# A change to a kernel

A Trainium2 kernel in raw Bass. Each change is traced through the code before it is run; then its result is given, and at the end why.

## The inputs

From the reference program:

~~~python
D_MODEL = 1024
BATCH = 1
SEQ = 512
DEPTH = 1
D_FF = 2816
D_PLE = 256
D_GMLP = D_MODEL
N_SGU_GROUPS = 4
CHUNK = 128
D_POOL = D_MODEL
POOL_WINDOWS = (2, 4, 8, 16)
N_POOL_GROUPS = len(POOL_WINDOWS)
D_IN = 2 * D_GMLP + D_POOL + 2 * D_MODEL
EPS = 1e-6
PLE_DIM = 256
D_MIX = D_MODEL
HEAD_DIM = 64
RMS_EPS = 1e-6
CONV_W = D_MIX // 4
CONV_K = 3
NSA_HEADS = 6
NSA_KV_HEADS = 2
NSA_GROUP = NSA_HEADS // NSA_KV_HEADS
NSA_W = NSA_HEADS * HEAD_DIM
NSA_KV_W = NSA_KV_HEADS * HEAD_DIM
CMP_BLOCK = 32
CMP_STRIDE = 16
SLC_BLOCK = 64
SLC_TOPK = 16
WIN = 512
Q_BLOCK = 128
FORCE_SCORE = 1e4
DIL_PAIRS = ((128, 1), (512, 4), (2048, 16))
DIL_HEADS_PER_PAIR = 2
DIL_HEADS = DIL_HEADS_PER_PAIR * len(DIL_PAIRS)
DIL_W = DIL_HEADS * HEAD_DIM
DIL_BLOCK = 128
IN_SIZES = ((CONV_W,) * 4
            + (NSA_W,) + (NSA_KV_W,) * 6
            + (NSA_HEADS * 3, NSA_W)
            + (DIL_W,) * 4)
D_IN_2 = sum(IN_SIZES)
_drawn_inputs = setup_inputs
def setup_inputs(seed=0):
    out = dict(first_inputs(seed))
    for name, value in second_inputs(seed + 1).items():
        if name != "x":
            out[name + "_2"] = value
    return out
def setup_inputs(seed=0):
    import zlib
    import numpy as np
    out = dict(_drawn_inputs(seed))
    spreads = {}
    factors = {'ffn1_pre_g': 4.346,
     'ffn1_post_g': 6.114,
     'mix_pre_g': 3.965,
     'sgu_norm_g': 23.774,
     'sgu_b': 8.0,
     'pool_scale': 6.094,
     'mix_post_g': 4.649,
     'ffn2_pre_g': 7.28,
     'ffn2_post_g': 8.0,
     'ple_pre_g': 8.0,
     'ple_post_g': 5.193,
     'norm_mix_2': 3.697,
     'conv_b_2': 34.098,
     'cmp_pe_2': 3.257,
     'p_2': 4.297,
     'w_ple_gate_2': 6.116,
     'w_ple_proj_2': 4.275}
    for name, (base, spread) in spreads.items():
        noise = np.random.default_rng([zlib.crc32(name.encode()), seed]).standard_normal(out[name].shape)
        drawn = base * np.exp(spread * noise) if base else spread * noise
        out[name] = __import__('jax').numpy.asarray(drawn.astype(out[name].dtype))
    for name, factor in factors.items():
        out[name] = (out[name] * factor).astype(out[name].dtype)
    return out
~~~

## The kernel

This version passes the check below. Parts that the changes do not touch are left out, as marked.

~~~python
from contextlib import ExitStack
import concourse.bass as bass
from concourse import mybir
F32 = mybir.dt.float32
F32R = mybir.dt.float32r
BF16 = mybir.dt.bfloat16
ALU = mybir.AluOpType
ACT = mybir.ActivationFunctionType
AX = mybir.AxisListType.X
T = 512
D = 1024
FF = 2816
KD = D // 128
NEG = -1.0e30
EPS = 1e-6
NRAW = 3
NSPLIT = 3
AHEAD = 2
COLS = [("ffn1_pre_g", 8), ("ffn1_post_g", 8), ("mix_pre_g", 8), ("sgu_norm_g", 8), ("pool_scale", 8),
        ("mix_post_g", 8), ("ffn2_pre_g", 8), ("ffn2_post_g", 8), ("ple_pre_g", 8), ("ple_post_g", 8),
        ("norm_mix_2", 8), ("norm_final_2", 8), ("conv_w_2", 6), ("conv_b_2", 2)]
class Queue:
    def __init__(self, sem):
        self.sem, self.count, self.items, self.met = sem, 0, [], {}
    def put(self, make, *after, inc=True):
        waits = []
        for tok in flat(after):
            key = tok[0].name
            if self.met.get(key, 0) < tok[1]:
                self.met[key] = tok[1]
                waits.append(tok)
        self.items.append((waits, make, self.sem if inc else None))
        if inc:
            self.count += 1
            return (self.sem, self.count)
        return None
    def run(self, eng):
        for waits, make, sem in self.items:
            for s, v in waits:
                eng.wait_ge(s, v)
            ins = make(eng)
            if sem is not None:
                ins.then_inc(sem, 1)
def flat(toks):
    for t in toks:
        if t is None:
            continue
        if isinstance(t, list):
            yield from flat(t)
        else:
            yield t
def now(*toks):
    last = {}
    for s, v in flat(toks):
        if s.name not in last or last[s.name][1] < v:
            last[s.name] = (s, v)
    return list(last.values())
class Ring:
    def __init__(self, aps):
        self.aps, self.free, self.at = aps, [[] for _ in aps], 0
    def take(self):
        i = self.at % len(self.aps)
        self.at += 1
        return i, self.aps[i], self.free[i]
class Operand:
    def __init__(self, hi, lo, first=0):
        self.hi, self.lo, self.first = hi, lo, first
        n = hi.shape[1]
        self.ready = [[] for _ in range(n)]
        self.early = [[] for _ in range(n)]
        self.war = [[] for _ in range(n)]
def two_blocks(nc, a, out):
    ctx = ExitStack()
    with ctx:
        def sem(name):
            return ctx.enter_context(nc.semaphore(name))
        base, top = 16512, 229344
        place = {"at": base}
        def at(name, shape, dt, offset):
            return nc.alloc_sbuf_tensor_at(name, shape, dt, offset=offset)
        def sb(name, shape, dt):
            n = 1
            for s in shape[1:]:
                n *= s
            n *= 2 if dt == BF16 else 4
            o = place["at"]
            place["at"] = o + (n + 31) // 32 * 32
            assert place["at"] <= top, (name, place["at"] - top)
            return at(name, shape, dt, o), o
# ... lines 90 to 96 left out
        f, f_o = sb("f", [128, KD, T], F32)
        raw, _ = sb("raw", [128, NRAW, 1024], F32)
        whi, _ = sb("whi", [128, NSPLIT, 1024], F32R)
        wlo, _ = sb("wlo", [128, NSPLIT, 1024], F32R)
# ... lines 101 to 158 left out
        G = [ctx.enter_context(nc.psum_tensor(f"G{i}", [128, T], F32)) for i in range(4)]
        X = [ctx.enter_context(nc.psum_tensor(f"X{i}", [128, T], F32)) for i in range(4)]
        gfree = [[] for _ in range(4)]
        xfree = [[] for _ in range(4)]
        pe, dve, sca, pool, sp = (Queue(sem(n)) for n in ("s_pe", "s_dve", "s_act", "s_pool", "s_sp"))
        raw_sem = [sem(f"s_raw{i}") for i in range(NRAW)]
        s_out = sem("s_out")
        n_sem = [0]
        def load(q, dst, src, *after):
            n_sem[0] += 1
            s = sem(f"s_ld{n_sem[0]}")
            q.put(lambda e: e.dma_start(dst, src).then_inc(s, 16), *after, inc=False)
            return (s, 16)
        def mm(o, lhs, rhs, start, stop, *after, inc=False):
            return pe.put(lambda e: e.matmul(o, lhs, rhs, start=start, stop=stop), *after, inc=inc)
        def tr(o, i, idn, *after, inc=False):
            return pe.put(lambda e: e.transpose(o, i, idn), *after, inc=inc)
        def act(o, i, fn, *after, **kw):
            return sca.put(lambda e: e.activation(o, i, fn, **kw), *after)
        def copy(q, o, i, *after):
            if q is sca:
                return act(o, i, ACT.Copy, *after)
            return q.put(lambda e: e.tensor_copy(o, i), *after)
        def tt(q, o, i0, i1, op, *after):
            return q.put(lambda e: e.tensor_tensor(o, i0, i1, op), *after)
        def stt(o, i0, s, i1, op0, op1, *after):
            return dve.put(lambda e: e.scalar_tensor_tensor(o, i0, s, i1, op0, op1), *after)
        def ts(q, o, i, s1, s2, op0, op1, *after):
            if s2 is None:
                return q.put(lambda e: e.tensor_scalar(o, i, s1, None, op0), *after)
            return q.put(lambda e: e.tensor_scalar(o, i, s1, s2, op0, op1), *after)
        def red(o, i, op, *after, **kw):
            return dve.put(lambda e: e.tensor_reduce(o, i, AX, op, **kw), *after)
        def rec(o, i, *after):
            return dve.put(lambda e: e.reciprocal(o, i), *after)
# ... lines 194 to 196 left out
        units = []
        split_done, pe_done = [], []
        sent = [0]
        raw_count = [0] * NRAW
        raw_tok = []
        def add_units(pieces_of, nk, wid):
            first = len(units)
            for k0 in range(0, nk, 2):
                units.append((pieces_of(k0, min(2, nk - k0)), min(2, nk - k0), wid))
            return (first, nk, wid)
        def plain(w, parts, row0=0):
            def pieces(k0, n):
                o, got = 0, []
                for c0, c1 in parts:
                    src = w[row0 + k0 * 128:row0 + (k0 + n) * 128, c0:c1].rearrange("(k p) c -> p k c", p=128)
                    got.append((0, 128, 0, n, o, c1 - c0, src))
                    o += c1 - c0
                return got
            return pieces
        def send(j):
            pieces, nk, wid = units[j]
            s = j % NRAW
            after = split_done[j - NRAW] if j >= NRAW else []
            v = raw[:, s, 0:nk * wid].rearrange("p (k c) -> p k c", k=nk)
            for p0, p1, k0, n, o, c, src in pieces:
                dst = v[p0:p1, k0:k0 + n, o:o + c] if o is not None else c(v[p0:p1, k0])
                sp.put(lambda e, dst=dst, src=src: e.dma_start(dst, src).then_inc(raw_sem[s], 16), after, inc=False)
                raw_count[s] += 16
            raw_tok.append((raw_sem[s], raw_count[s]))
        def split(j):
            pieces, nk, wid = units[j]
            n = nk * wid
            r, d = j % NRAW, j % NSPLIT
            used = pe_done[j - NSPLIT] if j >= NSPLIT else None
            hi = act(whi[:, d, 0:n], raw[:, r, 0:n], ACT.Copy, raw_tok[j], used)
            split_done.append([hi])
            lows.append((j, wlo[:, d, 0:n], raw[:, r, 0:n], whi[:, d, 0:n].bitcast(F32), [hi, raw_tok[j], used]))
        lows = []
        def low_parts():
            while lows:
                j, o, w, hi, after = lows.pop(0)
                split_done[j].append(tt(dve, o, w, hi, ALU.subtract, after))
        reach = [0]
        def ahead(n):
            low_parts()
            while len(split_done) <= min(n + reach[0], len(units) - 1):
                while sent[0] <= min(len(split_done) + NRAW - 1, len(units) - 1):
                    low_parts()
                    send(sent[0])
                    sent[0] += 1
                split(len(split_done))
        background = []
        def pump():
            while background:
                try:
                    next(background[0])
                    return
                except StopIteration:
                    background.pop(0)
        def drain_background():
            while background:
                pump()
        def gemm(group, x, tiles, by_token=False, order=None, pumps=(), hooks=None, ks=None):
            first, nk, wid = group
            done = [None] * tiles
            order = order or list(range(tiles))
            for u in range(0, nk, 2):
                n = first + u // 2
                ahead(n)
                if lows and lows[0][0] <= n:
                    low_parts()
                d = n % NSPLIT
                kn = min(2, nk - u)
                tok = None
                for ti, m in enumerate(order):
                    for kk in range(kn):
                        k = ks[u + kk] if ks else u + kk
                        wv = [w[:, d, kk * wid:(kk + 1) * wid] for w in (whi, wlo)]
                        xv = [v[:, x.first + k, :] for v in (x.hi, x.lo)]
                        for wi, xi in ((0, 0), (1, 0), (0, 1)):
                            if by_token:
                                o, lhs, rhs = G[m][:, 0:wid], xv[xi][:, m * 128:(m + 1) * 128], wv[wi]
                            else:
                                lhs = wv[wi][:, m * 128:(m + 1) * 128]
                                o, rhs = G[m][:, :], xv[xi]
                            s, e = u + kk == 0 and wi + xi == 0, u + kk == nk - 1 and xi == 1
                            inc = (kk == kn - 1 and xi == 1) and (u + kk == nk - 1 or ti == tiles - 1)
                            tok = mm(o, lhs, rhs, s, e, split_done[n], (x.ready if xi else x.early)[x.first + k],
                                     gfree[m] if s else None, inc=inc)
                            if e:
                                done[m] = tok
                    low_parts()
                    if ti in pumps:
                        pump()
                    if hooks and (u, ti) in hooks:
                        hooks[u, ti]()
                pe_done.append(tok)
            for k in range(nk):
                x.war[x.first + k] = [pe_done[-1]]
            return done
        at_bank = [0]
        def gemm_tile(n):
            b = at_bank[0] % 2
            at_bank[0] += 1
            ahead(n)
            d = n % NSPLIT
            for k in range(KD):
                for wi, xi in ((0, 0), (1, 0), (0, 1)):
                    w, x = (whi, wlo)[wi][:, d, k * 128:(k + 1) * 128], (XO.hi, XO.lo)[xi][:, k, :]
                    s, e = k == 0 and wi + xi == 0, k == KD - 1 and xi == 1
                    t = mm(G[b][:, :], w, x, s, e, split_done[n], (XO.ready if xi else XO.early)[k], gfree[b] if s else None, inc=e)
                if k % 2:
                    pump()
                if k == 3:
                    low_parts()
            pe_done.append(t)
            for k in range(KD):
                XO.war[k] = [t]
            return b, t
        def split_tile(i, t, tok, x, k):
            hi = act(x.hi[:, k, :], t, ACT.Copy, tok, x.war[k])
            lo = tt(dve, x.lo[:, k, :], t, x.hi[:, k, :].bitcast(F32), ALU.subtract, hi, x.war[k])
            x.early[k], x.ready[k] = [hi], [hi, lo]
            if i is not None:
                tmps.free[i] = [lo]
        XO, AO, BO = Operand(xh, xl), Operand(ah, al), Operand(bh, bl)
        PO = Operand(bh, bl, 4)
        A = a
        plan = {}
        def ffn_units(name, wg, wu, wd):
            for hf, (g0, g1) in enumerate(((0, 6), (6, 11))):
                for g in range(g0, g1):
                    c = g * 256
                    def pieces(k0, n, c=c):
                        return [(0, 128, 0, n, o, 256,
                                 w[k0 * 128:(k0 + n) * 128, c:c + 256].rearrange("(k p) c -> p k c", p=128))
                                for o, w in ((0, wg), (256, wu))]
                    plan[name, "gu", g] = add_units(pieces, KD, 512)
                for c in range(2):
                    plan[name, "dn", hf, c] = add_units(plain(wd, [(c * 512, c * 512 + 512)], g0 * 256),
                                                        2 * (g1 - g0), 512)
        def two(name, w, nk, c0=0):
            for c in range(2):
                plan[name, c] = add_units(plain(w, [(c0 + c * 512, c0 + c * 512 + 512)]), nk, 512)
        def inter(names):
            for c in range(2):
                for name, w, nk, c0 in names:
                    plan[name, c] = add_units(plain(w, [(c0 + c * 512, c0 + c * 512 + 512)]), nk, 512)
        ffn_units("ffn1", A["ffn1_w_gate"][0], A["ffn1_w_up"][0], A["ffn1_w_down"][0])
        win = A["w_in"][0]
        two("v", win, KD, D)
        two("u", win, KD, 0)
        two("c", win, KD, 2 * D)
        inter([("ga", win, KD, 3 * D), ("oa", A["w_out_a"][0], KD, 0)])
        inter([("gb", win, KD, 4 * D), ("ob", A["w_out_b"][0], KD, 0)])
        two("wo", A["w_o"][0], KD)
        ffn_units("ffn2", A["ffn2_w_gate"][0], A["ffn2_w_up"][0], A["ffn2_w_down"][0])
        for name, c in (("pp", 0), ("pg", 0), ("pg", 1), ("pp", 1)):
            w, nk = (A["ple_w_proj"][0], 2) if name == "pp" else (A["ple_w_gate"][0], KD)
            plan[name, c] = add_units(plain(w, [(c * 512, c * 512 + 512)]), nk, 512)
        w2 = A["w_in_2"][0]
        for name, parts in (("dq", [(2578, 2962)]), ("dk", [(2962, 3346)]), ("dv", [(3346, 3730)]),
                            ("vg", [(1792, 1920), (2048, 2194)])):
            plan[name] = add_units(plain(w2, parts), KD, sum(c1 - c0 for c0, c1 in parts))
        def column(*parts):
            o, got = 0, []
            for c0, c1 in parts:
                got.append((0, 128, 0, KD, o, c1 - c0, w2[:, c0:c1].rearrange("(k p) c -> p k c", p=128)))
                o += c1 - c0
            units.append((got, KD, 128))
            return len(units) - 1
        def pair_column(c0, r_):
            return column(*[(c0 + 192 * g + 64 * r_, c0 + 192 * g + 64 * r_ + 64) for g in range(2)])
        tiles_in = [(("q", r_), pair_column(1024, r_)) for r_ in range(3)]
        tiles_in += [(("kv", n), column((c, c + 128))) for n, c in enumerate((1408, 1536, 1664, 1920))]
        tiles_in += [(("nz", r_), pair_column(2194, r_)) for r_ in range(3)]
        tiles_in += [((n, m), column((c + 128 * m, c + 128 * m + 128))) for n, c in (("b", 0), ("c", 256))
                     for m in range(2)]
        tiles_in += [((n, m), column((c + 128 * m, c + 128 * m + 128))) for m in range(2)
                     for n, c in (("h", 512), ("z", 768))]
        tiles_in += [(("dz", m), column((3730 + 128 * m, 3858 + 128 * m))) for m in range(3)]
        wout2 = A["w_out_2"][0]
        out2_k = [0, 1, 2, 3, 5, 6, 7, 4]
        def wout_pieces(c0):
            def rows(p0, p1, k, r0):
                return (p0, p1, k, 1, 0, 512, wout2[r0:r0 + p1 - p0, c0:c0 + 512].rearrange("p (k c) -> p k c", k=1))
            def pieces(k0, n):
                got = []
                for i, k in enumerate(out2_k[k0:k0 + n]):
                    if 2 <= k < 5:
                        got += [rows(64 * g, 64 * g + 64, i, 256 + 192 * g + 64 * (k - 2)) for g in range(2)]
                    else:
                        got.append(rows(0, 128, i, k * 128))
                return got
            return pieces
        for c in range(2):
            plan["out2", c] = add_units(wout_pieces(c * 512), KD, 512)
        inter([("pg2", A["w_ple_gate_2"][0], KD, 0), ("pp2", A["w_ple_proj_2"][0], 2, 0)])
        xrow = f[:, :, :].rearrange("p k t -> p (k t)").rearrange("p (i c) -> p i c", i=4)
        grow = tmp_t[0:8, 3, 0:128]
        g_tok = load(sp, grow, A["ffn1_pre_g"][0].rearrange("(a c) -> a c", c=128))
        x_tok = []
        for n in range(4):
            x_tok.append(load(sp, xrow[:, :, n * 256:(n + 1) * 256],
                              A["x"][0].rearrange("(i p) c -> p i c", p=128)[:, :, n * 256:(n + 1) * 256]))
            if n < 3:
                send(n)
                sent[0] += 1
        colat, r = {}, 0
        for name, n in COLS:
            colat[name] = r
            r += n
        def col(name, m):
            return cols[:, colat[name] + m:colat[name] + m + 1]
        k1 = pool.put(lambda e: e.memset(ident[:, :], 0.0))
        k_id = pool.put(lambda e: e.affine_select(out=ident[:, :], in_=ident[:, :], compare_op=ALU.not_equal, fill=1.0,
                                                  base=0, pattern=[[-1, 128]], channel_multiplier=1), k1)
        k_ones = pool.put(lambda e: e.memset(ones[:, :], 1.0))
        k_eps = pool.put(lambda e: e.memset(eps[:, :], EPS))
        k_g = tr(X[2][:, 0:8], grow, ident[0:8, 0:8], g_tok, k_id, inc=True)
        k_cols = copy(dve, cols[:, 0:8], X[2][:, 0:8], k_g)
        xfree[2] = [k_cols]
        tmps.free[3] = [k_g]
        def lo(k):
            XO.ready[k] = [stt(XO.lo[:, k, :], h[:, k, :], col("ffn1_pre_g", k), XO.hi[:, k, :].bitcast(F32), ALU.mult,
                               ALU.subtract, XO.early[k])]
        h_tok = [None] * KD
        f_tok = [None] * KD
        def turn(k):
            b = k % 2
            for i in range(4):
                t = tr(X[b][:, i * 128:(i + 1) * 128], xrow[:, i, k * 128:(k + 1) * 128], ident[:, :],
                       x_tok[k // 2], k_id, xfree[b], inc=(i == 3))
            h_tok[k] = copy(dve, h[:, k, :], X[b][:, :], t)
            xfree[b] = [h_tok[k]]
            XO.early[k] = [act(XO.hi[:, k, :], h[:, k, :], ACT.Copy, h_tok[k], k_cols, scale=col("ffn1_pre_g", k))]
            f_tok[:] = [[t] for _ in range(KD)]
        for k in range(4):
            turn(k)
            if k:
                lo(k - 1)
            if k == 1:
                split(0)
            if k == 2:
                low_parts()
        lo(3)
        hs = [h[:, m, :] for m in range(KD)]
        fs = [f[:, m, :] for m in range(KD)]
        def sqrt_soon():
            act(lnr[:, 0:1], eps[:, 0:1], ACT.Sqrt, k_eps)
        class Sums:
            def __init__(self):
                self.first, self.acc, self.k_acc = True, None, None
            def gather(self, tile, tok):
                if self.acc is None:
                    self.ai, self.acc, fr = acts.take()
                    self.k_acc = act(self.acc, tile, ACT.Square, tok, fr)
                    return
                i, s, fr = sqs.take()
                k = act(s, tile, ACT.Square, tok, fr)
                self.k_acc = tt(pool, self.acc, self.acc, s, ALU.add, k, self.k_acc)
                sqs.free[i] = [self.k_acc]
            def gathered(self, last=False):
                acts.free[self.ai] = [self.total(self.acc, self.k_acc, last)]
            def add(self, tile, tok, last=False, ring=sqs):
                i, s, fr = ring.take()
                ring.free[i] = [self.total(s, act(s, tile, ACT.Square, tok, fr), last)]
            def total(self, s, k, last):
                for i in range(4):
                    self.t = mm(X[0][:, i:i + 1], s[:, i * 128:(i + 1) * 128], ones[:, 0:1], self.first and i == 0,
                                last and i == 3, k, k_ones, xfree[0] if self.first else None, inc=(i == 3))
                self.first = False
                return self.t
            def factor(self):
                k = act(rtok[:, :], X[0][:, 0:4], ACT.Sqrt, self.t, k_eps, rtok_free[0], bias=eps[:, 0:1],
                        scale=1.0 / D)
                xfree[0] = [k]
                self.rt = rec(rtok[:, :], rtok[:, :], k)
                rtok_free[0] = [self.rt]
            def diagonal(self):
                self.si, self.s, fr = sqs.take()
                self.dg = []
                for i in range(4):
                    o, r = self.s[:, i * 128:(i + 1) * 128], rtok[:, i:i + 1]
                    if i % 2:
                        self.dg.append(act(o, ident[:, :], ACT.Copy, self.rt, fr, scale=r))
                    else:
                        self.dg.append(ts(dve, o, ident[:, :], r, None, ALU.mult, None, self.rt, fr))
                rtok_free[0] = now(self.dg)
            def spread(self):
                for i in range(4):
                    t = mm(X[1][:, i * 128:(i + 1) * 128], ones[:, :], self.s[:, i * 128:(i + 1) * 128], True, True,
                           self.dg[i], xfree[1], inc=(i == 3))
                sqs.free[self.si] = [t]
                return t
        rtok_free = [None]
        class Stats(Sums):
            def tile(self, m):
                self.gather(hs[m], h_tok[m])
            def hooks(self):
                def last():
                    self.gathered(True)
                    self.factor()
                    self.diagonal()
                def end():
                    t = self.spread()
                    self.k = copy(dve, rpre[:, :], X[1][:, :], t)
                    xfree[1] = [self.k]
                return {(6, 0): last, (6, 2): end}
        def operand_hi(m, gain, tok):
            XO.early[m] = [act(XO.hi[:, m, :], hs[m], ACT.Copy, tok, k_cols, XO.war[m], scale=gain)]
        def operand_lo(m, gain):
            k = stt(XO.lo[:, m, :], hs[m], gain, XO.hi[:, m, :].bitcast(F32), ALU.mult, ALU.subtract, XO.early[m],
                    XO.war[m])
            XO.ready[m] = [k]
        class First(Stats):
            def pair(self, k):
                turn(k)
                split(len(split_done))
                turn(k + 1)
                lo(k)
                low_parts()
                lo(k + 1)
            def all(self):
                self.pair(6)
                reach[0] = AHEAD
                for m in range(KD):
                    self.tile(m)
            def hooks(self):
                return {(0, 2): lambda: self.pair(4), (2, 1): self.all, **Stats.hooks(self)}
        class Post(Sums):
            def __init__(self):
                Sums.__init__(self)
                self.toks = [None] * KD
                self.between = lambda: None
                self.k = None
            def tile(self, j, tok):
                self.toks[j] = tok
                if j < 4:
                    self.gather(fs[j], tok)
                else:
                    self.add(fs[j], tok, j == KD - 1, sqs if j < 6 else acts)
            def hooks(self):
                return {(6, 0): self.gathered}
            def factors(self):
                self.factor()
                self.diagonal()
            def along(self):
                self.k = self.spread()
            def end(self, gain, then):
                if self.k is None:
                    self.factors()
                    self.along()
                k = self.k
                st = Stats()
                for m in range(KD):
                    s = stt(fs[m], fs[m], gain(m), X[1][:, :], ALU.mult, ALU.mult, k, self.toks[m], k_half)
                    h_tok[m] = tt(dve, hs[m], hs[m], fs[m], ALU.add, s, h_tok[m])
                    f_tok[m] = [h_tok[m]]
                    operand_hi(m, col(then, m), h_tok[m])
                    st.tile(m)
                    if m == 0:
                        self.between()
                    if m:
                        operand_lo(m - 1, col(then, m - 1))
                    if m == 4:
                        ahead(len(split_done) - AHEAD)
                    if m == 5:
                        low_parts()
                operand_lo(KD - 1, col(then, KD - 1))
                xfree[1] = [s]
                return st
        def ffn(name, st, post_n, then, pumps=(), fill=None):
            hid = lambda i: (AO, i) if i < 8 else (BO, i - 8)
            toks = [None] * KD
            post = Post()
            for hf, (g0, g1) in enumerate(((0, 6), (6, 11))):
                for g in range(g0, g1):
                    done = gemm(plan[name, "gu", g], XO, 4, order=[0, 2, 1, 3], hooks=st.hooks() if g == 0 else None,
                                pumps=pumps if g else ())
                    made = []
                    for p in range(2):
                        si, s, fr = acts.take()
                        k = tt(dve, s, G[p][:, :], rpre[:, :], ALU.mult, st.k, done[p], fr)
                        gfree[p] = [k]
                        k1 = act(s, s, ACT.Silu, k)
                        i, t, fr = tmps.take()
                        k = tt(dve, t, G[2 + p][:, :], rpre[:, :], ALU.mult, done[2 + p], fr)
                        gfree[2 + p] = [k]
                        k = tt(pool, t, t, s, ALU.mult, k1, k)
                        acts.free[si] = [k]
                        made.append((i, t, k))
                    for p, (i, t, k) in enumerate(made):
                        split_tile(i, t, k, *hid(2 * (g - g0) + p))
                nk = 2 * (g1 - g0)
                both = Both(AO, BO, nk)
                for c in range(2):
                    done = gemm(plan[name, "dn", hf, c], both, 4, hooks=post.hooks() if hf and c else None)
                    if hf and c:
                        sqrt_soon()
                    def take(m, hf=hf, c=c, done=done):
                        j = 4 * c + m
                        if hf == 0:
                            toks[j] = act(fs[j], G[m][:, :], ACT.Copy, done[m], f_tok[j])
                        else:
                            toks[j] = tt(dve, fs[j], G[m][:, :], fs[j], ALU.add, done[m], toks[j])
                        gfree[m] = [toks[j]]
                        if hf:
                            post.tile(j, toks[j])
                    if fill and hf and c:
                        fill(take, post)
                    else:
                        for m in range(4):
                            take(m)
                both.close()
            return post.end(lambda m: half[:, 8 * post_n + m:8 * post_n + m + 1], then)
        class Both:
            def __init__(self, p, q, n):
                self.p, self.q, self.n, self.first = p, q, n, 0
                self.early, self.ready = p.early + q.early, p.ready + q.ready
                self.war = [None] * 16
                self.hi, self.lo = Pair(p.hi, q.hi), Pair(p.lo, q.lo)
            def close(self):
                for k in range(self.n):
                    (self.p if k < 8 else self.q).war[k % 8] = self.war[k]
        class Pair:
            def __init__(self, p, q):
                self.p, self.q = p, q
            def __getitem__(self, at):
                return self.p[at] if at[1] < 8 else self.q[:, at[1] - 8, :]
        k_idb = k_inv = k_mc = k_mb = k_md = k_cm = k_half = k_wst = sgb_t = pw_t = None
        def prepare():
            nonlocal k_idb, k_inv, k_mc, k_mb, k_md, k_cm, k_half, k_wst, sgb_t, pw_t, k_cols
            ti, rows, fr = tmps.take()
            g_toks = []
            for name, n in COLS:
                src = A[name][0].rearrange("k (a c) -> (k a) c", c=128) if name == "conv_w_2" else \
                    (A[name] if name == "norm_final_2" else A[name][0]).rearrange("(a c) -> a c", c=128)
                g_toks.append(load(sp, rows[colat[name]:colat[name] + n, 0:128], src, fr))
            ws_t = load(pool, wsr[:, :, :], A["sgu_w"][0].rearrange("g t s -> t g s"))
            sgb_t = load(pool, sgub[:, :, :].rearrange("p g t -> p (g t)"),
                         A["sgu_b"].rearrange("a g t -> a (g t)").partition_broadcast(128))
            pw_t = load(pool, poolw[:, :, :, :], A["pool_w"][0].rearrange("g (k p) d -> p g k d", p=128))
            for g in range(4):
                k_ws = pool.put(lambda e, g=g: e.affine_select(out=wsr[:, g, :], in_=wsr[:, g, :], pattern=[[-1, 128]],
                                                               channel_multiplier=1, compare_op=ALU.is_ge, fill=0.0,
                                                               base=0), ws_t)
            k_idb = copy(pool, identb[:, :], ident[:, :], k_id)
            for t in range(15):
                k_inv = pool.put(lambda e, t=t: e.memset(inv[:, t:t + 1], 1.0 / (t + 1)))
            yield
            yield
            yield
            k_g = tr(X[2][:, 0:104], rows[0:104, 0:128], ident[0:104, 0:104], g_toks, xfree[2], inc=True)
            k_cols = copy(dve, cols[:, :], X[2][:, 0:104], k_g)
            xfree[2] = [k_cols]
            tmps.free[ti] = [k_g]
            k_half = [ts(dve, half[:, 8 * n:8 * n + 8], cols[:, colat[w]:colat[w] + 8], 0.5, None, ALU.mult, None,
                         k_cols) for n, w in enumerate(("ffn1_post_g", "ffn2_post_g"))]
            yield
            for g in range(4):
                t = tr(X[2][:, g * 128:(g + 1) * 128], wsr[:, g, :], ident[:, :], k_ws, xfree[2], inc=(g == 3))
            k_wst = copy(dve, wst[:, :, :].rearrange("p g s -> p (g s)"), X[2][:, :], t)
            xfree[2] = [k_wst]
            yield
            zero = scr[:, 0, 0:128]
            k_z = pool.put(lambda e: e.memset(zero, 0.0))
            keep = dict(compare_op=ALU.is_ge, fill=NEG, base=0)
            k_mc = pool.put(lambda e: e.affine_select(out=mcaus[:, :], in_=zero, pattern=[[-1, 128]],
                                                      channel_multiplier=1, **keep), k_z)
            k_mb = pool.put(lambda e: e.affine_select(out=mband[:, 0, :], in_=zero, pattern=[[1, 128]],
                                                      channel_multiplier=-1, **keep), k_z)
            k_mb = copy(pool, mband[:, 1, :], mcaus[:, :], k_mc)
            zc = scr[:, 0, 0:124].rearrange("p (i n) -> p i n", i=4)
            k_cm = pool.put(lambda e: e.affine_select(out=mcmp[:, :, :], in_=zc, pattern=[[128, 4], [-16, 31]],
                                                      channel_multiplier=1, compare_op=ALU.is_ge, fill=NEG, base=-31), k_z)
            k_md = []
            for n, (d, md) in enumerate(((4, md4), (16, md16))):
                o = scr[0:d, 1, n * 128:n * 128 + 128].rearrange("p (a b) -> p a b", b=d)
                kz = pool.put(lambda e, o=o: e.memset(o, 0.0))
                ko = pool.put(lambda e, o=o, d=d: e.affine_select(out=o, in_=o, compare_op=ALU.not_equal, fill=1.0, base=0,
                                                                  pattern=[[0, 128 // d], [1, d]],
                                                                  channel_multiplier=-1), kz)
                oh = scr[0:d, 1, n * 128:n * 128 + 128]
                kp = mm(X[3][:, n * 128:n * 128 + 128], oh, oh, True, True, ko, inc=True)
                mt = scr[:, 0, 128 + n * 128:256 + n * 128]
                kd = ts(dve, mt, X[3][:, n * 128:n * 128 + 128], -1.0, -NEG, ALU.add, ALU.mult, kp)
                k0 = copy(pool, md[:, 0, :], mt, kd)
                k_md.append(pool.put(lambda e, md=md, mt=mt: e.affine_select(
                    out=md[:, 1, :], in_=mt, pattern=[[-1, 128]], channel_multiplier=1, **keep), kd))
                xfree[3] = [kd]
            for k in range(4):
                BO.war[k] = now(t, k_md, k_cm, kp)
            yield
        background.append(prepare())
        st = ffn("ffn1", First(), 0, "mix_pre_g", pumps=(3,))
        k_ln = [None] * 4
        v_tok = [[None, None] for _ in range(4)]
        for c in range(2):
            done = gemm(plan["v", c], XO, 4, by_token=True, hooks=st.hooks() if c == 0 else None)
            for i in range(4):
                v = vtok[:, i, c * 512:(c + 1) * 512]
                v_tok[i][c] = act(v, G[i][:, :], ACT.Gelu_apprx_tanh, done[i], f_tok, st.rt, scale=rtok[:, i:i + 1])
                gfree[i] = [v_tok[i][c]]
                k_bn = dve.put(lambda e, i=i, c=c, v=v: e.bn_stats(bnst[:, i, c, :], v), v_tok[i][c])
        rtok_free[0] = now(rtok_free, v_tok)
        for i in range(4):
            k_ag = dve.put(lambda e, i=i: e.bn_aggr(mv[:, i, :], bnst[:, i, :, :]), k_bn)
        k = act(lnr[:, :], mv[:, :, 1], ACT.Sqrt, k_ag, k_eps, bias=eps[:, 0:1])
        k_lr = rec(lnr[:, :], lnr[:, :], k)
        for i in range(4):
            k_ln[i] = ts(dve, vtok[:, i, :], vtok[:, i, :], mv[:, i, 0:1], lnr[:, i:i + 1], ALU.subtract, ALU.mult,
                         k_lr, v_tok[i])
        def sgu(j, si, u, k_u):
            b = 1 + j % 2
            for i in range(4):
                t = mm(X[b][:, i * 128:(i + 1) * 128], vtok[:, i, j * 128:(j + 1) * 128], wst[:, j // 2, :],
                       True, True, k_ln, k_wst, xfree[b], inc=(i == 3))
            ti, s, fr = tmps.take()
            bb = sgub[:, j // 2, :].unsqueeze(1).to_broadcast([128, 4, 128])
            k = stt(s.rearrange("p (i t) -> p i t", i=4), X[b][:, :].rearrange("p (i t) -> p i t", i=4),
                    col("sgu_norm_g", j), bb, ALU.mult, ALU.add, t, sgb_t, fr)
            xfree[b] = [k]
            k = tt(pool, s, s, u, ALU.mult, k, k_u)
            acts.free[si] = [k]
            split_tile(ti, s, k, AO, j)
            k_sgu[0] = t
            yield
        k_sgu = [None]
        for c in range(2):
# ... lines 727 to 753 left out
        def windows(c):
            for m in range(4):
                j = 4 * c + m
                gi = j // 2
                w = 2 << gi
                lo, src, k = 0, cpad[:, m, :], [k_c[m], k_csum[0]]
                for n in range(gi + 1):
                    dst, sh = csum[:, n % 2, :], 1 << n
                    lo += sh
                    k = [tt(pool, dst[:, lo:528], src[:, lo:528], src[:, lo - sh:528 - sh], ALU.add, k)]
                    src = dst
                yield
# ... lines 766 to 786 left out
        y_tok = [None] * KD
        def gated(gname, oname, x, use, st, hooks=({}, {}), soon=False):
            for c in range(2):
                done = gemm(plan[gname, c], XO, 4, pumps=(1, 3), hooks=hooks[c])
                if not pools:
                    drain_background()
# ... lines 793 to 812 left out
                for m in range(4):
# ... lines 814 to 817 left out
                    acts.free[si] = [k]
                while later:
                    later.pop(0)()
        later = []
        def use_a(j, ps, s, toks):
            y_tok[j] = tt(dve, fs[j], ps, s, ALU.mult, toks, k_cend, k_sgu)
            return y_tok[j]
        def use_b(j, ps, s, toks):
            ti, t, fr = tmps.take()
            k0 = tt(dve, t, ps, s, ALU.mult, toks, fr)
            k = tt(pool, t, t, fs[j], ALU.add, k0, y_tok[j])
            f_tok[j] = [k]
            tmps.free[ti] = None
            later.append(lambda: split_tile(ti, t, k, AO, j))
            return k0
# ... lines 833 to 835 left out
        for c in range(2):
            done = gemm(plan["wo", c], AO, 4, hooks=post.hooks() if c else None)
            if c:
                sqrt_soon()
            for m in range(4):
# ... lines 841 to 843 left out
                post.tile(j, k)
        st = post.end(lambda m: col("mix_post_g", m), "ffn2_pre_g")
        def embed(k_p, *after):
            for k in range(2):
                for i in range(4):
                    t = tr(X[3][:, i * 128:(i + 1) * 128], prow[:, i, k * 128:(k + 1) * 128], ident[:, :],
                           k_p, xfree[3], inc=(i == 3))
                ti, s, fr = tmps.take()
                kc = copy(dve, s, X[3][:, :], t, fr)
                xfree[3] = [kc]
                PO.war[4 + k] = now(*after)
                split_tile(ti, s, kc, PO, 4 + k)
                yield
            BO.war[6] = BO.war[7] = [t]
# ... lines 858 to 860 left out
        def project(take, post):
            def rest():
                take(2)
                take(3)
                post.factors()
            take(0)
            take(1)
            done = gemm(plan["pp", 0], PO, 4, hooks={(0, 0): rest, (0, 3): post.along})
            def store_e():
                for m in range(4):
                    k_e[m] = act(emb[:, m, :], G[m][:, :], ACT.Copy, done[m])
                    gfree[m] = [k_e[m]]
# ... lines 873 to 875 left out
        def use_p(j, ps, s, tk):
            if ps is None:
                ps = emb[:, j, :]
            k = tt(dve, fs[j], ps, s, ALU.mult, tk, f_tok, k_e)
            post.tile(j, k)
            return k
        gated("pg", "pp", PO, use_p, st, hooks=(st.hooks(), post.hooks()), soon=True)
        AO.war = [now(AO.war, post.toks) for _ in range(KD)]
        st = post.end(lambda m: col("ple_post_g", m), "norm_mix_2")
        k_b2 = now(PO.war, BO.war, AO.war)
        def store(done, dst, *after, scale=None):
            got = []
            for m, d in enumerate(dst):
                got.append(stt(d, G[m][:, :], scale[m] if scale else 1.0, rpre[:, :], ALU.mult, ALU.mult, st.k, done[m],
                               *after))
                gfree[m] = [got[-1]]
            return got
        k_dq = store(gemm(plan["dq"], XO, 3, hooks=st.hooks()), [dq[:, m, :] for m in range(3)], k_b2,
                     scale=[0.125] * 3)
        k_dk = store(gemm(plan["dk"], XO, 3), [dk[:, m, :] for m in range(3)], k_b2)
# ... lines 896 to 906 left out
        def stats(n):
            o = n_stat[0]
            n_stat[0] += n
            assert o + n <= 256
            return stat[:, o:o + n]
        class Bank:
            def __init__(self, ap, free, i):
                self.ap, self.of, self.i = ap, free, i
            @property
            def free(self):
                return self.of[self.i]
            @free.setter
            def free(self, toks):
                self.of[self.i] = toks
# ... lines 921 to 924 left out
        def turn(name, banks):
            turns[name] += 1
            return banks[turns[name] % len(banks)]
        def qk(q, k, k0, i, masks, nm, den, *after):
            bank = turn("s", s_banks)
# ... lines 930 to 932 left out
            for mi, (o, mw, m) in enumerate(masks):
                t = mm(bank.ap[:, o:o + mw], identb[:, :], m, False, mi == len(masks) - 1,
                       k_idb, k_mc, k_mb, k_md, inc=(mi == len(masks) - 1))
            k1 = red(nm, bank.ap[:, 0:n], ALU.max, t, k_stat, negate=True)
            pi, p, fr = prbs.take()
# ... lines 938 to 940 left out
        def turn_p(pi, p, nb, k, q):
            bank = turn("t", t_banks)
            for b in range(nb):
                t = tr(bank.ap[:, b * 128:(b + 1) * 128], p[:, b * 128:(b + 1) * 128], ident[:, :], k, bank.free,
                       inc=(b == nb - 1))
            prbs.free[pi] = [t]
            ti, o, fr = ptrs.take()
            kc = copy(q, o[:, 0:nb * 128], bank.ap[:, 0:nb * 128], t, fr)
            bank.free = [kc]
            return ti, o, kc
        k_od = [None] * 4
        def dilated():
# ... lines 953 to 969 left out
            def combine(s):
                st = state[s]
                nM, r_ = st["s"][:, 0:1], st["s"][:, 1:2]
                k = red(nM, st["nm"], ALU.min, [p[3] for p in st["p"]])
                k = act(st["w"], st["nm"], ACT.Exp, k, bias=nM, scale=-1.0)
                k = tt(dve, st["dw"], st["den"], st["w"], ALU.mult, k)
                k = red(r_, st["dw"], ALU.add, k)
                k = rec(r_, r_, k)
                k = ts(dve, st["w"], st["w"], r_, None, ALU.mult, None, k)
                st["k"] = [ts(dve, p[1], p[1], st["w"][:, gi:gi + 1], None, ALU.mult, None, k)
                           for gi, p in enumerate(st["p"])]
            def weigh(n):
                i, j, gi = items[n]
                bank = o_banks[i % len(o_banks)]
                ti, o, kc = turned.pop(n)
                nb = state[n // 3]["p"][gi][2]
# ... lines 986 to 999 left out
            yield
            for n in range(len(items)):
                s, gi = n // 3, n % 3
                if gi == 2 and s + 1 < 8:
                    combine(s + 1)
                pi, p, nb, _ = state[s]["p"][gi]
                turned[n] = turn_p(pi, p, nb, state[s]["k"][gi], dve if n % 2 else sca)
                if n + 4 < len(items):
                    scores(n + 4)
                if n:
                    weigh(n - 1)
                yield
            weigh(len(items) - 1)
        def sigmoid(dst, src, *after):
            k = act(dst, src, ACT.Exp, *after, scale=-1.0)
            return rec(dst, dst, ts(dve, dst, dst, 1.0, None, ALU.add, None, k))
# ... lines 1016 to 1086 left out
            def finish():
                k1 = red(dn, pc, ALU.add, k)
                k1 = ts(dve, dn, dn, 1e-30, None, ALU.max, None, k1)
                k1 = rec(dn, dn, k1)
                gc = gates[:, :, :].rearrange("p i (n b) -> p (i n) b", b=3)[:, :, 0]
                k1 = tt(dve, dn, dn, gc, ALU.mult, k1, k_gt)
                k_pc[0] = [tt(dve, pc, pc, bc(dn), ALU.mult, k1), k_vc]
                for n in range(KD):
                    AO.war[n] = now(k_od, k_b2, k_pe, k_pc[0])
            k_pc.append(finish)
        def sparse():
# ... lines 1098 to 1101 left out
            def scores(n):
                r_, i, g, b = items[n]
                nm, den = stats(1), stats(1)
                sl = slice(64 * g, 64 * g + 64)
                state[n] = (den, *qk(qn[sl, r_, :], kvn[sl, 2 + b, :], 0, i, [(128 * i, 128, mcaus[:, :])], nm, den,
                                     k_q, k_kv))
            def scale(n):
                r_, i, g, b = items[n]
                den, pi, p, nb, k = state[n]
                c = (g * 3 + r_) * 3 + 1 + b
                k = rec(den, den, k)
                scaled[n] = ts(dve, p, p, den, gates[:, i, c:c + 1], ALU.mult, ALU.mult, k, k_gt)
            def coarse(n):
                r_, _, g, _ = items[n]
                bank = turn("t", t_banks)
                for i in range(4):
                    t = tr(bank.ap[0:31, i * 128:(i + 1) * 128], pcmp[:, i * 6 + g * 3 + r_, 0:31], ident[:, :],
                           k_pc[0], bank.free, inc=(i == 3))
                pct_tok[g] = copy(sca, sq_t[0:31, g, :], bank.ap[0:31, :], t, pct_free[g])
                bank.free = [pct_tok[g]]
            def weigh(n):
# ... lines 1123 to 1136 left out
                if i == 3 and g == 1 and b == 1:
# ... lines 1138 to 1141 left out
                    split_tile(ti, y, k, AO, 2 + r_)
            assert all(k_q + k_kv)
            scores(0)
            yield
# ... lines 1146 to 1151 left out
            yield
            for n in range(len(items)):
                if n + 1 < len(items):
                    scale(n + 1)
                if n + 2 < len(items) and items[n + 2][1] == 0 and items[n + 2][3] == 0:
                    coarse(n + 2)
                turned[n] = turn_p(*state.pop(n)[1:4], scaled.pop(n), dve if n % 2 else sca)
                if n + 3 < len(items):
                    scores(n + 3)
                if n:
                    weigh(n - 1)
                yield
            weigh(len(items) - 1)
            sqs.free = [pct_free[0], pct_free[1]]
        def attention():
            yield from dilated()
            yield from compress()
            yield from sparse()
# ... lines 1170 to 1181 left out
        def store_tile(n, dst, *after, scale=1.0):
            b, t = gemm_tile(n)
            gfree[b] = [stt(dst, G[b][:, :], scale, rpre[:, :], ALU.mult, ALU.mult, st.k, t, *after)]
            return gfree[b][0]
        for (name, m), n in tiles_in:
# ... lines 1187 to 1194 left out
            elif name in "bc":
                assert all(k_od)
                kept[name, m] = store_tile(n, (cab if name == "b" else cac)[:, m, :], k_b2, k_od)
            elif name == "h":
# ... lines 1199 to 1212 left out
            for last_tile, other, first in ((("z", 1), "h", 0), (("dz", 2), None, 5)):
# ... lines 1214 to 1223 left out
                elif other and (name, m) == ("dz", 0):
                    while later:
                        later.pop(0)()
        drain_background()
        while later:
            later.pop(0)()
        k_all = now(k_pc[0], AO.ready, list(kept[n, m] for n in "bch" for m in range(2)))
# ... lines 1231 to 1241 left out
        class Final(Sums):
            def __init__(self):
                Sums.__init__(self)
                self.gained = []
            def tile(self, j):
                if j < 4:
                    self.gather(hs[j], h_tok[j])
                else:
                    self.add(hs[j], h_tok[j], j == KD - 1, sqs if j < 6 else acts)
                self.gained.append(ts(dve, fs[j], hs[j], col("norm_final_2", j), None, ALU.mult,
                                      None, h_tok[j], k_att))
            def hooks(self):
                return {(6, 0): self.gathered}
        last = Final()
        def use_p2(j, ps, s, tk):
            ti, t, fr = tmps.take()
            k0 = tt(dve, t, ps, s, ALU.mult, tk, fr)
            h_tok[j] = tt(dve, hs[j], hs[j], t, ALU.add, k0, h_tok[j], XO.ready[j])
            tmps.free[ti] = [h_tok[j]]
            last.tile(j)
            return k0
        gated("pg2", "pp2", PO, use_p2, None, hooks=({}, last.hooks()), soon=True)
        last.factor()
        orow = out[0].rearrange("(i p) c -> p i c", p=128)
# ... lines 1266 to 1282 left out
        def _(e):
            sp.run(e)
            e.wait_ge(s_out, 16 * KD)
        @block.gpsimd
        def _(e):
            pool.run(e)
        @block.vector
        def _(e):
            dve.run(e)
        @block.scalar
        def _(e):
            sca.run(e)
        @block.tensor
        def _(e):
            pe.run(e)
_INS = ["x", "p", "ffn1_pre_g", "ffn1_w_gate", "ffn1_w_up", "ffn1_w_down", "ffn1_post_g", "mix_pre_g", "w_in",
# ... lines 1299 to 1302 left out
_OUTS = [((1, 512, 1024), "float32")]
def kernel(**inputs):
# ... lines 1305 to 1310 left out
    for name in _INS:
        v = _np.ascontiguousarray(inputs[name])
        arrays[f"in_{name}_dram"] = v
        args[name] = nc.dram_tensor(f"in_{name}_dram", v.shape, _mybir.dt.from_np(v.dtype), kind="ExternalInput").ap()
    outs = []
    for i, (shape, dtype) in enumerate(_OUTS):
        dt = _mybir.dt.from_np(_np.dtype(dtype))
        outs.append(nc.dram_tensor(f"out_{i}_dram", shape, dt, kind="ExternalOutput").ap())
# ... lines 1319 to 1322 left out
~~~

## The check

Each version is built for the chip and then run in the instruction-level simulator with its race detector on. The run must end, and the outputs must be finite and agree with the reference within bounds. A version can fail by a data race, a semaphore race, a deadlock, NaN or inf, wrong values, a read of memory that it has not written, or a refusal by the build. The simulator fills memory that was never written with NaN and refuses most reads of bytes that still belong to an earlier tile. The race detector takes semaphore waits and drains, with what follows from them, as order. Queue order serves between TensorE's matmuls and transposes, except in the row-tile case below; on another engine it does not order a compute instruction's write after an earlier compute instruction's read, whatever the distance. It also counts as data races, when nothing orders them, two engines on one PSUM bank and 32-partition quadrant, reads included; two matmuls from different row tiles of one tiling mode into one bank and quadrant; and two Pool instructions in which different Q7 cores both read or both write the same 16 partitions, the cores being counted from each operand's start partition. A wait on an engine's compute instruction covers its earlier compute instructions. Most reads of SBUF or PSUM bytes last written under another tensor's name are refused, padding included.

## Change 1, to the kernel above

~~~diff
--- before.py
+++ after.py
@@ -422,6 +422,10 @@
                                ALU.subtract, XO.early[k])]
         h_tok = [None] * KD
         f_tok = [None] * KD
+        def split_send():
+            split(len(split_done))
+            send(sent[0])
+            sent[0] += 1
         def turn(k):
             b = k % 2
             for i in range(4):
@@ -435,11 +439,12 @@
             turn(k)
             if k:
                 lo(k - 1)
-            if k == 1:
-                split(0)
+            if k in (1, 3):
+                split_send()
             if k == 2:
                 low_parts()
         lo(3)
+        low_parts()
         hs = [h[:, m, :] for m in range(KD)]
         fs = [f[:, m, :] for m in range(KD)]
         def sqrt_soon():
@@ -512,18 +517,18 @@
         class First(Stats):
             def pair(self, k):
                 turn(k)
-                split(len(split_done))
                 turn(k + 1)
                 lo(k)
+                split_send()
+                lo(k + 1)
                 low_parts()
-                lo(k + 1)
+                for m in range(k - 4, k) if k == 4 else range(4, KD):
+                    self.tile(m)
             def all(self):
                 self.pair(6)
                 reach[0] = AHEAD
-                for m in range(KD):
-                    self.tile(m)
             def hooks(self):
-                return {(0, 2): lambda: self.pair(4), (2, 1): self.all, **Stats.hooks(self)}
+                return {(0, 0): lambda: self.pair(4), (2, 0): self.all, **Stats.hooks(self)}
         class Post(Sums):
             def __init__(self):
                 Sums.__init__(self)
~~~

### Trace

1. The diff, hunk by hunk.
   - Hunk 1 adds `split_send()`: `split(len(split_done))`, then `send(sent[0])`, then `sent[0] += 1`. It touches the `raw`, `whi` and `wlo` slots, `raw_sem`, and the `sca` and `sp` queues.
   - Hunk 2 replaces `split(0)` at k = 1 by `split_send()` at k = 1 and k = 3, and adds `low_parts()` after `lo(3)`.
   - Hunk 3 reorders `First.pair`: both turns, `lo(k)`, `split_send()`, `lo(k + 1)`, `low_parts()`, then the `tile(m)` calls (0 to 3 for k = 4, 4 to 7 for k = 6). `all` loses its tile loop. The hooks move from (0, 2) and (2, 1) to (0, 0) and (2, 0).

2. State before the start-up loop. The x-load loop runs `send(n)` for n = 0, 1, 2, so `sent[0]` is 3 and raw slots 0, 1, 2 hold units 0, 1, 2. The first units come from `ffn_units("ffn1", ...)`. Each has two pieces of width 256, `wid` 512 and `nk` 2, so n = 1024 fills a slot. Each piece adds 16, so `raw_tok[0]` is (`raw_sem[0]`, 32), and likewise 32 for units 1 and 2.

3. k = 1: `split_send()` runs `split(0)`, with r = 0, d = 0 and `used` None. It queues on `sca` `hi = act(whi[:, d, 0:n], raw[:, r, 0:n], ACT.Copy, raw_tok[j], used)`. Then `split_done.append([hi])` makes `split_done[0]` a list of one token. The low part is only recorded, by `lows.append((j, wlo..., raw[:, r, 0:n], ...))`. No DVE instruction exists for it yet, because `low_parts` alone queues it and appends its token.

4. Still at k = 1, `send(3)` runs at once: s = 3 % 3 = 0, and `after = split_done[j - NRAW]` is `split_done[0]`, now `[hi]`. Could the list object, extended later, carry the low token into this wait? `Queue.put` evaluates `for tok in flat(after)` immediately and stores the finished `waits`. A later append to `split_done[0]` does not reach it. The SP DMA therefore waits for `s_act` at hi and nothing from `s_dve` on this account. The second piece has the same token already in `met`, so it adds none.

5. Does an earlier SP item already wait for the DVE low part? SP holds the gain load `g_tok`, the x loads and units 0 to 2. The x loads carry no `after`, and `send` for j < 3 uses `[]`. The low part does not exist when unit 3 is queued, so no earlier item can name it. The left-out lines 90 to 96, 101 to 158 and 194 to 196 come before any split and cannot name its token either.

6. k = 2: after `turn(2)` and `lo(1)`, `low_parts()` pops unit 0 and queues `tt(dve, o, w, hi, ALU.subtract, after)`. Its operands are `wlo[:, 0, 0:1024]`, `raw[:, 0, 0:1024]` and the bitcast `whi`. It waits for hi, `raw_tok[0]` and `used`. So it reads raw slot 0 after hi.

7. Can the DMA into slot 0 precede or overlap that read? Both events hang on hi only. SP starts `dma_start(dst, src)` into `raw[:, 0]` once hi is done. DVE first runs `copy(dve, h[:, 2, :], ...)`, which needs PE transposes, and `lo(1)`, and only then the subtract. Nothing makes SP wait for the subtract, and nothing makes the subtract precede the DMA's writes. The Trainium skill describes the engines as independent processors that meet only through semaphores, so unsynchronised access to one memory is a hazard. Unit 3's weights can land while DVE subtracts unit 0's rounding from slot 0. In the before version this did not arise, since `ahead` calls `low_parts()` before each `send`. This is a write after read with no order on the same bytes, found whatever the timing of the DMA.

8. Could the DVE wait `raw_sem[0] >= 32` be met by unit 3's increments instead? Unit 3's DMAs start after hi, and hi itself waited for 32. The value 32 is thus reached by unit 0's two pieces alone, and the DVE's hi wait comes with it. No semaphore race is seen here.

9. k = 3: `split_send()` runs `split(1)` (slot 1, `wlo` slot 1) and `send(4)`, which waits on `split_done[1]` = `[hi]`. The added `low_parts()` after `lo(3)` queues the subtract for unit 1 afterwards. The same gap appears on raw slot 1.

10. Hook (0, 0), `pair(4)`: `split(2)`, then `send(5)` into slot 2 on hi only; `lo(5)` and `low_parts()` follow. Hook (2, 0), `pair(6)`: `split(3)` with `used = pe_done[0]`, which exists because u = 0 has ended; then `send(6)` into slot 0 on hi of unit 3 only. The pattern is the same, four occurrences in all.

11. Does the order of the raw list break? `raw_tok` is appended by `send` in order 3, 4, 5, 6, and `split(3)` finds `raw_tok[3]`. At u = 4, `ahead(2)` with `reach` 2 has `len(split_done)` 4 and `sent[0]` 7. Since 7 <= 6 is false, nothing is sent, and `split(4)` finds `pe_done[1]`. The bookkeeping holds, with no index error.

12. The moved tiles. `self.tile(m)` for 0 to 3 in `pair(4)` uses `h_tok[0..3]`, set by the start-up turns. For 4 to 7 in `pair(6)`, `turn(6)` and `turn(7)` have run and `pair(4)` supplied 4 and 5. `gather` uses `sca` and `pool` only and no PSUM. The first `total` into `X[0]` comes at hook (6, 0) and waits on `xfree[0]`, set by `turn(6)`. That closes.

13. Does the first GEMM find its operands? At u = 0 it reads k = 0 and 1, at u = 2 k = 2 and 3, at u = 4 k = 4 and 5. `lo(4)` and `lo(5)` are queued at (0, 0), and `lo(6)` and `lo(7)` at (2, 0), so `XO.ready` is set before each use. Queue cycles: hi of unit 3 waits on `pe_done[0]`, whose matmuls precede `turn(6)` on the PE queue; no cycle there.

14. Weighing. The fault in steps 4 to 7 is present on every build of this code: the refill of raw slot 0 by unit 3 is not ordered after the DVE subtract that reads it. Wrong low parts may follow, but the race detector would meet the missing order first. The forecast is a data race in `raw`, between an SP DMA write and a DVE read.

Verdict before the run: it fails with a data race (chance of passing: 3 in 100).

### Result

The version failed with a data race.

~~~text
RaceCondition: Single-core race (core 0)
READ(raw_57) without proper synchronization with prior op WRITE(raw_57) that updates s_raw0 to 48, but this READ only waited on s_raw0 >= 32. The prior op is SDMA packets on HWDGE queue of SP (qSPDynamicHW) engines 0,1,2,3,4,5,6,7,8,9,10,11,12,13,14,15 (#11 on engine 0).
Prior Instruction I-130 :  SP DMACopy wait:S[s_act]>=3 out=[dt.float32@raw_57_set:[[3072, 128], [512, 2], [1, 256]]] in=[dt.float32@in_ffn1_w_gate_dram_set+2162688:[[2816, 128], [360448, 2], [1, 256]]] queue=qSPDynamicHW mode=Copy oob_is_err=True cce_op=AluOpType.bypass single_packet=False ant_dge_precooked=True  update:S[s_raw0]+=16
Current Instruction I-1518 : DVE TensorTensor wait:S[s_raw0]>=32 out=[dt.float32r@wlo_59_set:[[3072, 128], [1, 1024]]] in=[dt.float32@raw_57_set:[[3072, 128], [1, 1024]], dt.float32@whi_58_set:[[3072, 128], [1, 1024]]] op=AluOpType.subtract  update:S[s_dve]++1
~~~

## Trying a fix

Step 7 found it. I-130 is the first piece of unit 3: offset 2162688 is 768 * 2816, its `s_act` >= 3 is unit 0's hi, and it lifts `s_raw0` from 32 to 48. I-1518 is unit 0's subtract, reading slot 0 after `s_raw0` >= 32 only.

~~~diff
--- before.py
+++ after.py
@@ -425,4 +425,5 @@
         def split_send():
             split(len(split_done))
+            low_parts()
             send(sent[0])
             sent[0] += 1
~~~

With `low_parts()` ahead of `send`, `split_done[j - NRAW]` holds hi and the subtract when the refill reads it, at all four calls. The subtract now stands earlier on DVE. At `pair(6)` it waits for `pe_done[0]`, whose matmuls need only operands queued before, so no cycle appears. Counts stay: four splits and seven sends before `ahead(2)`. The remaining risk is the earlier tiles, whose rings rest partly on left-out lines. Chance of passing: 92 in 100.

The patched version passed the check.

The run confirms that the added `low_parts()` orders the refills behind the subtracts; the patched version was not run on a chip. It cures the fault at all four `split_send()` calls and keeps their early sends. It gives up the late place of the subtracts on DVE, such as behind `lo(k + 1)` in `pair`. The later `low_parts()` calls at k = 2, after `lo(3)` and in `pair` now find `lows` empty.

## Why change 1 failed

The rule comes from the code: `put` flattens `after` into waits when it is called, so a token appended later never reaches them, and only `low_parts()` appends the subtract's token. Before the change, `ahead` ran `low_parts()` before each send that refills a slot.

A chip could be harmed: the Trainium skill's overview page calls unsynchronised access by independent engines a real hazard. Unit 0's low part could be formed from unit 3's weights. No chip run shows it.

The trace in hindsight. Steps 4 to 7 decided it, and they hold: waits are frozen at `put`, and the refill of slot 0 and the DVE subtract share only hi. Step 5 touched left-out lines, but only to say that no token existed yet, which the printed order supports. The failing run settles the slot 0 pair alone. The like pairs for units 4, 5 and 6 in steps 9 and 10 were not reported by it; the patched version orders them through the same line. Steps 8, 11, 12 and 13 closed their doubts on the printed lines, and the pass of the patched version agrees with them.

To carry over. When a change moves a buffer refill ahead of a deferred reader, check that the reader's token, or another one that orders the refill after it, is already in the list when `put` flattens it; a token appended afterwards adds nothing to that wait.
